# A change to a kernel

A Trainium2 kernel in raw Bass. Each change is traced through the code before it is run; then its result is given, and at the end why.

## The inputs

From the reference program:

~~~python
D_MODEL = 1024
BATCH = 1
SEQ = 512
DEPTH = 2
N_EVEN = (DEPTH + 1) // 2
N_ODD = DEPTH // 2
GDN_HEAD_DIM = 128
GDN_WIDTH = D_MODEL // 2
GDN_HEADS = GDN_WIDTH // GDN_HEAD_DIM
CONV_K = 4
CHUNK = 64
S5_WIDTH = D_MODEL - GDN_WIDTH
S5_GROUP = 16
S5_GROUPS = S5_WIDTH // S5_GROUP
S5_STATE = 64
SB_HEAD_DIM = 128
SB_HEADS = D_MODEL // SB_HEAD_DIM
QBLOCK = 128
FFN_HIDDEN = -(-8 * D_MODEL // (3 * 256)) * 256
EVEN_IN = 4 * GDN_WIDTH + 2 * GDN_HEADS + S5_WIDTH
NORM_EPS = 1e-6
kernel_name = "hybrid_gdn_s5_stickbreak_adaln"
~~~

The reference program's inputs, by name, type and shape:

~~~text
x: float32 [1, 512, 1024]
c: float32 [1, 1024]
ada_w: float32 [2, 1024, 6144]
ada_b: float32 [2, 6144]
norm_mix_w: float32 [2, 1024]
norm_ffn_w: float32 [2, 1024]
ffn_w_in: float32 [2, 1024, 5632]
ffn_w_out: float32 [2, 2816, 1024]
hy_w_in: float32 [1, 1024, 2568]
hy_conv_w: float32 [1, 4, 1536]
hy_a_log: float32 [1, 4]
hy_dt_bias: float32 [1, 4]
hy_head_norm_w: float32 [1, 128]
s5_lam_re: float32 [1, 32, 64]
s5_lam_im: float32 [1, 32, 64]
s5_log_dt: float32 [1, 32]
s5_b_re: float32 [1, 32, 64, 16]
s5_b_im: float32 [1, 32, 64, 16]
s5_c_re: float32 [1, 32, 16, 64]
s5_c_im: float32 [1, 32, 16, 64]
s5_d: float32 [1, 512]
s5_glu_w: float32 [1, 512, 512]
s5_glu_b: float32 [1, 512]
hy_w_out: float32 [1, 1024, 1024]
sb_w_in: float32 [1, 1024, 3072]
sb_w_out: float32 [1, 1024, 1024]
final_norm_w: float32 [1024]
~~~

## The kernel

This version passes the check below. Parts that the changes do not touch are left out, as marked.

~~~python
from contextlib import ExitStack
import numpy as np
import concourse.bass as bass
from concourse import mybir
F32 = mybir.dt.float32
F32R = mybir.dt.float32r
I32 = mybir.dt.int32
ALU = mybir.AluOpType
ACT = mybir.ActivationFunctionType
AX = mybir.AxisListType
P = 128
T = 512
D = 1024
KT = D // P
TT = T // P
# ... lines 16 to 20 left out
G, GH, GP = 32, 16, 64
PAIRS = G // 2
SC = 8
NC = T // SC
HALVES = (12, 10)
FT = sum(HALVES)
B_U, B_QKV, B_Z, B_GLU, B_OUT0, B_FF0 = 0, 4, 16, 20, 24, 32
# ... lines 28 to 49 left out
def trunk(nc, x, c, ada_w, ada_b, norm_mix_w, norm_ffn_w, ffn_w_in, ffn_w_out, hy_w_in, hy_conv_w,
# ... lines 51 to 54 left out
    with ctx:
        base = -(-nc.sbuf_base // 64) * 64
        def at(name, offset, shape, dt=F32):
            return nc.alloc_sbuf_tensor_at(name, shape, dt, offset=base + round(offset * KB))
# ... lines 59 to 62 left out
        hn_hi = at("hn_hi", 64, [P, KT, T], F32R)
        hn_lo = at("hn_lo", 80, [P, KT, T], F32R)
        ff_hi = at("ff_hi", 96, [P, 12, T], F32R)
        ff_lo = at("ff_lo", 120, [P, 12, T], F32R)
# ... lines 67 to 75 stand in the diff
        bb_re, bb_im = (at(n, 117 + i, [P, PAIRS, GH]) for i, n in enumerate(("bb_re", "bb_im")))
        w_ba = at("w_ba", 119, [P, KT, 8])
        w_ba_hi, w_ba_lo = at("w_ba_hi", 119.25, [P, KT, 8], F32R), at("w_ba_lo", 119.5, [P, KT, 8], F32R)
        u_perm = at("u_perm", 96, [P, 4, SC, NC])
        v_re = at("v_re", 120, [P, PAIRS, SC + 1, GH])
        v_im = at("v_im", 129, [P, PAIRS, SC + 1, GH])
# ... lines 82 to 88 left out
        v_t = at("v_t", 154, [P, PAIRS // 2, SC + 1, GH])
        wt_t = at("wt_t", 186, [P, 1024])
        turn_sin, turn_cos = at("turn_sin", 170, [P, PAIRS, NC]), at("turn_cos", 198.5, [P, PAIRS, NC])
        turn_t = at("turn_t", 202.5, [P, PAIRS, 32])
        scan_a, scan_b = at("scan_a", 178, [P, PAIRS, NC]), at("scan_b", 182, [P, PAIRS, NC])
        pw_re, pw_im = (at(n, 176.25 + 0.5625 * i, [P, SC + 1, PAIRS])
# ... lines 95 to 126 left out
        def small(name, shape, dt=F32):
# ... lines 128 to 130 left out
        ident, ones, triu, tril, below = (small(n, [P, P])
# ... lines 132 to 134 left out
        tmp = [small(f"tmp{i}", [P, T]) for i in range(2)]
        S = at("S", 194.5, [P, NH, P])
        sq = small("sq", [P, T])
        sq_sum = small("sq_sum", [P, T])
# ... lines 139 to 141 left out
        vb = small("vb", [P, 97])
        ada_bias = small("ada_bias", [P, 96])
        mod = small("mod", [P, 96])
        c_col, c_act = small("c_col", [P, 8]), small("c_act", [P, 8])
        n_scale = small("n_scale", [P, KT])
        cst = small("cst", [P, 2])
        ss, rstd = small("ss", [P, TT]), small("rstd", [P, TT])
# ... lines 149 to 155 left out
        turn_n, turn_m = small("turn_n", [P, 2, PAIRS]), small("turn_m", [P, 2, PAIRS])
        decay = small("decay", [P, PAIRS])
        lam = small("lam", [P, 12, PAIRS])
# ... lines 159 to 161 left out
        EPS_C, ONE_C = cst[:, 0:1], cst[:, 1:2]
        CONV, NMIX, NFFN, NFIN, S5D, GLUB, HNW = 0, 48, 64, 80, 88, 92, 96
        banks = ctx.enter_context(nc.psum_tensor("banks", [P, 8, T], F32))
        bank = [banks[:, i, :] for i in range(8)]
# ... lines 166 to 168 left out
        def sem(name):
            return ctx.enter_context(nc.semaphore(name))
# ... lines 171 to 173 left out
        x_in, vec_in, c_in, lam_in, bc_in, gdn_in = (sem(n) for n in (
            "x_loaded", "vectors_loaded", "c_loaded", "lambda_loaded", "b_and_c_loaded",
            "gdn_vectors_loaded"))
# ... lines 177 to 182 stand in the diff
        ada1_ld = [sem(f"ada1_loaded{s}") for s in range(2)]
        ada_used, mod_sum, mod_done = sem("ada_tiles_used"), sem("mod_summed"), sem("mod_ready")
        sq_done, sq_added, ss_done = sem("squares_ready"), sem("squares_added"), sem("mean_square_ready")
        sd_done, diag_done, rb_done = sem("norm_root_ready"), sem("norm_diag_ready"), sem("norm_rows_ready")
        h_scaled, hi_norm, hn_done = sem("h_scaled"), sem("hn_hi_done"), sem("hn_done")
        dve_step, act_step, pool_step = sem("dve_steps"), sem("act_steps"), sem("pool_steps")
        dt_done, lam_exp, lam_trig = (sem(n) for n in ("dt_ready", "lambda_angles", "lambda_trig"))
        lam_t, pw_done, c_t, c_done, bb_done, v_done, wt_done, wt_t_done, w_done = (sem(n) for n in (
# ... lines 191 to 220 left out
            "sb_scores_done", "sb_scores_copied", "sb_exp", "sb_softplus"))
        sb_spe, sb_hi, sb_lo, sb_c, sb_w, sb_p, sb_o, sbo_hi, sbo_done = (sem(n) for n in (
# ... lines 223 to 229 stand in the diff
        out_done, out_added = sem("even_last_heads_projected"), sem("last_heads_added")
        fin_t, fin_copied, out_sem = sem("output_turned"), sem("output_copied"), sem("output_stored")
# ... lines 232 to 255 left out
        def _(sp):
            def load_slot(n, s, views, first=False):
                if not first:
                    sp.wait_ge(lo_done, n - 1)
                for dst, src in views:
                    sp.dma_start(dst, src).then_inc(raw_in[s], 16)
            def cols(wt, col, k=KT, width=256):
                def views(s):
                    half = k // 2
                    dst = raw[s][:, 0:k * width].rearrange("p (k m) -> p k m", k=k)
                    src = wt[:, bass.ds(col, width)].rearrange("(k p) m -> p k m", p=P)
                    return [(dst[:, 0:half, :], src[:, 0:half, :]), (dst[:, half:k, :], src[:, half:k, :])]
                return views
            def ada0_tile(part, t):
                n = 8 * part + t
                if n >= 18:
                    sp.wait_ge(ada_used, n - 1)
                src = ada_w[0].rearrange("(p t) n -> p t n", t=8)[:, t, part * D:(part + 1) * D]
                sp.dma_start(ada0_in[n % 2][:, :], src).then_inc(ada0_ld[n % 2], 16)
            x_rows = x[0].rearrange("(t p) d -> p t d", p=P)
            for t in range(TT):
                sp.dma_start(x_tok[:, t, :], x_rows[:, t, :]).then_inc(x_in, 16)
            w = hy_w_in[0]
            U0 = 4 * W + 2 * NH
            for g in range(8):
                rows = ada_w[0].rearrange("(p t) n -> p t n", t=8)[:, 2 * (g % 4):2 * (g % 4) + 2, :]
                sp.dma_start(ada_first[g // 2][:, 2 * (g % 2):2 * (g % 2) + 2, :],
                             rows[:, :, (g // 4) * D:(g // 4 + 1) * D]).then_inc(first_ld[g], 16)
# ... lines 284 to 292 left out
            for n in range(4, 6):
                load_slot(n, n % 2, cols(w, 256 * (n - 2))(n % 2))
            sp.wait_ge(u_out, 64)
            sp.wait_ge(v_done, 1)
# ... lines 297 to 308 stand in the diff
            for part in range(2, 5):
                for t in range(8):
                    ada0_tile(part, t)
# ... lines 312 to 314 left out
            for i in range(SC):
                if i == 0:
                    sp.wait_ge(y_done, 4)
                sp.dma_start(y_dram[i].rearrange("(g h) c -> h g c", h=GH),
                             u_rows[i * GH:(i + 1) * GH, :, :]).then_inc(y_out, 16)
# ... lines 320 to 330 left out
            def ffn(layer, slot):
                first = 0
                for half, n_f in enumerate(HALVES):
                    def in_slots(i):
                        for s in range(2):
                            sp.wait_ge(lo_done, slot + 2 * i + s - 1)
                            dst = raw[s][:, :].rearrange("p (k two m) -> p k two m", k=KT, two=2)
# ... lines 338 to 374 left out
        def _(pe):
# ... lines 376 to 379 left out
            def gemm(b, s, j, rhs_hi, rhs_lo, k_tiles=KT, width=256, units=1, last_tile=None):
                mh = whi[s][:, 0:k_tiles * width].rearrange("p (k m) -> p k m", k=k_tiles)
                ml = wlo[s][:, 0:k_tiles * width].rearrange("p (k m) -> p k m", k=k_tiles)
                c0, c1 = j * P, (j + 1) * P
# ... lines 384 to 391 left out
            def four_blocks(slot, unit, rhs_hi, rhs_lo, k_tiles=KT, first=False):
                for s in range(2):
                    slot_ready(slot + s)
                    for j in range(2):
                        r = 2 * s + j
                        if not first:
                            pe.wait_ge(block_free, unit + r - 3)
                        gemm(r, s, j, rhs_hi, rhs_lo, k_tiles)
# ... lines 400 to 412 left out
            def norm(n, mods=()):
                def mod_columns(part):
                    for k in range(KT):
                        last = pe.matmul(bank[3][:, 8 * part + k:8 * part + k + 1],
                                         ada1_acc[:, (part % 3) * D + k * P:(part % 3) * D + (k + 1) * P],
                                         ones[:, 0:1], start=True, stop=True)
                    return last
                pe.wait_ge(sq_added, 8 * (n + 1))
                for c_ in range(TT):
                    last = pe.matmul(bank[6][:, c_:c_ + 1], sq_sum[:, c_ * P:(c_ + 1) * P],
                                     ones[:, 0:1], start=True, stop=True)
                last.then_inc(ss_done, 1)
                if mods:
                    pe.wait_ge(ada_used, 64)
                    mod_columns(mods[0])
                pe.wait_ge(diag_done, n + 1)
                pe.matmul(bank[6][:, :], ones[:, :], diag[:, :, :].rearrange("p c i -> p (c i)"),
                          start=True, stop=True).then_inc(rb_done, 1)
                for part in mods[1:]:
                    last = mod_columns(part)
                if mods:
                    last.then_inc(mod_sum, 1)
            def mod_parts(part, accs, n_used):
                for n, acc in enumerate(accs):
                    pe.wait_ge(ada_used, n_used[n])
# ... lines 438 to 447 left out
            pe.wait_ge(x_in, 16 * TT)
            for k in range(KT):
                b = k % 4
                if k >= 4:
                    pe.wait_ge(x_done, k - 3)
# ... lines 453 to 456 left out
                if k == 3:
                    pe.wait_ge(lam_exp, 1)
                    pe.wait_ge(c_raw_in, 16 * 4)
                    for part in range(2):
                        for q in range(4):
                            last = pe.transpose(bank[4 + part][:, q * P:(q + 1) * P], c_raw[:, part, q, :],
                                                ident[:, :])
                    last.then_inc(c_t, 1)
# ... lines 465 to 473 stand in the diff
            for k in range(KT):
                last = pass3(bank[5][0:8, :], w_ba_hi[:, k, :], w_ba_lo[:, k, :], hn_hi[:, k, :],
                             hn_lo[:, k, :], k == 0, k == KT - 1)
            last.then_inc(ba_rows, 1)
            slot_ready(1)
            for j in range(2):
                gemm(2 + j, 1, j, hn_hi, hn_lo)
            pe.wait_ge(ba_copied, 1)
            pe.wait_ge(mod_done, 1)
            for t in range(TT):
                last = pe.transpose(bank[7][:, 300 + 8 * t:308 + 8 * t], ba_row[:, t * P:(t + 1) * P],
# ... lines 485 to 490 stand in the diff
                b = 4 + q % 3
                if q >= 3:
                    pe.wait_ge(k_done, q - 2)
                i0, par = 4 * (q // 2), q % 2
                rows = slice(64 * par, 64 * par + 64)
# ... lines 496 to 520 left out
            pe.wait_ge(u_in, 16 * SC)
            for part in range(2):
                for hb in range(2):
                    b = 4 + 2 * part + hb
                    for r in range(8):
# ... lines 526 to 536 stand in the diff
                    pe.wait_ge(block_free, B_Z + 2 * s + j - 3)
                    gemm(2 * s + j, s, j, hn_hi, hn_lo)
            pe.wait_ge(p_done, 4)
            pe.wait_ge(scan_done, 1)
            pe.wait_ge(m_done, 16 * (SC - 1))
            for q in range(4):
                if q == 3:
                    mod_parts(2, ada0_acc, (24, 32))
                    pe.wait_ge(mod_done, 2)
                par, i0 = q // 2, 8 * (q % 2)
# ... lines 547 to 887 left out
        def _(act):
            count = [0]
            def step(ins):
                count[0] += 1
                ins.then_inc(act_step, 1)
                act.wait_ge(act_step, count[0])
            def norm_root(n):
                act.wait_ge(ss_done, n + 1)
                act.activation(rstd[:, :], bank[6][:, 0:TT], ACT.Sqrt, bias=EPS_C, scale=1.0 / D)\
                   .then_inc(sd_done, 1)
# ... lines 898 to 905 left out
            act.activation(lam_raw[:, 2, :].rearrange("i (two p) -> i two p", two=2),
                           lam_raw[:, 3, 0:2].unsqueeze(2).to_broadcast([16, 2, GP]), ACT.Exp).then_inc(dt_done, 1)
            for part, src in enumerate((s5_c_re, s5_c_im)):
                rows = src[0].rearrange("(q g) h p -> (g h) q p", q=4)
                for two in range(2):
                    act.dma_start(c_raw[:, part, :, 64 * two:64 * two + 64], rows).then_inc(c_raw_in, 16)
# ... lines 912 to 926 left out
            def c_parts():
                act.wait_ge(c_t, 1)
                for par in range(2):
                    rows = slice(64 * par, 64 * par + 64)
                    for dst, b, scale in ((c_re, 4, 1.0), (nc_re, 4, -1.0), (nc_im, 5, -1.0)):
                        src = bank[b].rearrange("p (i two h) -> p i two h", two=2, h=GH)[rows, :, par, :]
                        last = act.activation(dst[rows, :, :], src, ACT.Copy, scale=scale)
                last.then_inc(c_done, 1)
# ... lines 935 to 949 stand in the diff
                act.wait_ge(raw_in[s], raw_value(n))
                if not first:
                    act.wait_ge(block_done, 2 * (n - 1))
                act.activation(whi[s][:, 0:width], raw[s][:, 0:width], ACT.Copy).then_inc(hi_done, 1)
            def hi_at(n0, i, per, s, width=2048):
                act.wait_ge(raw_in[s], 32 * (n0 // 2 + 1) + 16 * per * i)
                act.wait_ge(block_done, 2 * (n0 - 1) + 2 * per * i)
                act.activation(whi[s][:, 0:width], raw[s][:, 0:width], ACT.Copy).then_inc(hi_done, 1)
            def raw_value(n):
                return 32 * (n // 2 + 1)
            def norm_hi(n, shift, tiles=range(KT)):
                for k in tiles:
                    act.wait_ge(h_scaled, 8 * n + k + 1)
                    act.activation(hn_hi[:, k, :], tmp[k % 2][:, :], ACT.Identity,
                                   bias=mod[:, shift + k:shift + k + 1]).then_inc(hi_norm, 1)
            def norm(n, shift):
                norm_root(n)
                norm_hi(n, shift)
            def square(value, n, m, i=None):
                at_ = m if i is None else m + 4 * i
                act.wait_ge(block_free, value)
# ... lines 971 to 977 stand in the diff
            act.wait_ge(gdn_in, 32)
            act.activation(neg_a[:, :], neg_a[:, :], ACT.Exp).then_inc(neg_a_done, 1)
            for r in range(4):
                act.wait_ge(block_done, B_U + r + 1)
                act.activation(u_perm[:, r, :, :], perm(bank[r]), ACT.Copy).then_inc(block_free, 1)
                if r % 2:
                    hi(2 + r // 2, r // 2)
            def qkv(i):
                def tap(r):
                    act.wait_ge(block_done, B_QKV + 4 * i + r + 1)
                    if i == 0 and r == 0:
                        act.wait_ge(u_out, 64)
                    w3 = vb[:, CONV + 36 + r + 4 * i:CONV + 37 + r + 4 * i]
                    act.activation(conv[:, i, r, :], bank[r], ACT.Identity, scale=w3).then_inc(conv_tap, 1)
                def silu(r):
                    act.wait_ge(block_free, B_QKV + 4 * i + r + 1)
                    act.activation(conv[:, i, r, :], conv[:, i, r, :], ACT.Silu).then_inc(silu_done, 1)
                tap(0)
                tap(1)
                silu(0)
                hi_at(4, i, 2, 0)
                tap(2)
                silu(1)
                tap(3)
                silu(2)
                hi_at(5, i, 2, 1)
# ... lines 1004 to 1009 stand in the diff
            act.activation(beta[:, :, :], ba[:, :, 0:NH], ACT.Sigmoid).then_inc(beta_done, 1)
# ... lines 1011 to 1018 left out
            act.activation(k_fac[:, :, :], k_fac[:, :, :], ACT.Exp)
# ... lines 1020 to 1026 stand in the diff
                act.wait_ge(p_sum, q + 1)
                dst = (s_re, s_im)[q // 2]
# ... lines 1029 to 1035 stand in the diff
                    act.wait_ge(block_done, B_Z + r + 1)
                    act.activation(z_act[:, r, :], bank[r], ACT.Silu).then_inc(block_free, 1)
                hi(10 + s, s, 1024)
            for q in range(4):
                act.wait_ge(y_sum, q + 1)
                act.activation(u_pair[:, 8 * (q % 2):8 * (q % 2) + 8, q // 2, :], bank[4 + q].rearrange("p (g c) -> p g c", c=NC),
                               ACT.Copy).then_inc(y_done, 1)
            z_silu(0)
            z_silu(1)
            def drain(name, hd, dst, func=ACT.Copy):
# ... lines 1046 to 1049 left out
            for hd in range(NH):
                for w_, name in enumerate(("q", "k")):
                    q, b, _ = gp(name, hd)
                    act.wait_ge(gdn_done, q + 1)
                    if hd > 0:
                        act.wait_ge(qk_red, 2 * hd - 1 + w_)
                    act.activation(tmp[w_][:, :], bank[b], ACT.Square).then_inc(qk_sq, 1)
                    drain(name, hd, (q_tok, k_tok)[w_])
                drain("v", hd, v_tok)
            act.wait_ge(qk_red, 2 * NH)
            act.activation(qk_rn[:, :, :, :], qk_ss[:, :, :, :], ACT.Sqrt, bias=EPS_C).then_inc(qk_root, 1)
# ... lines 1061 to 1073 left out
            for r in range(4):
# ... lines 1075 to 1077 left out
                act.activation(tmp[r % 2][:, :], bank[r], ACT.Sigmoid,
                               bias=vb[:, GLUB + r:GLUB + r + 1]).then_inc(block_free, 1)
# ... lines 1080 to 1152 left out
            def projected(p_, m):
# ... lines 1154 to 1156 left out
                if kind < 2:
                    act.activation(sb_qk[:, kind, n + j, :], bank[b], ACT.Copy,
                                   scale=float(P) ** -0.5 if kind == 0 else 1.0).then_inc(block_free, 1)
# ... lines 1160 to 1222 left out
            for m in range(KT):
# ... lines 1224 to 1227 left out
                act.wait_ge(sq_added, 8 * 3 + m)
                act.activation(sq[:, :], h[:, m, :], ACT.Square).then_inc(sq_done, 1)
# ... lines 1230 to 1234 left out
            act.activation(rstd[:, :], ss[:, :], ACT.Sqrt, bias=EPS_C, scale=1.0 / D).then_inc(sd_done, 1)
            act.wait_ge(fin_rstd, 1)
            act.activation(out_tok[:, 3, :], out_tok[:, 3, :], ACT.Copy, scale=rstd[:, 3:4]).then_inc(tok_act, 1)
        @block.vector
        def _(dve):
            count = [0]
            def step(ins):
                count[0] += 1
                ins.then_inc(dve_step, 1)
# ... lines 1244 to 1251 stand in the diff
            step(dve.tensor_copy(lam[:, 0:3, :], bank[5][:, 0:48].rearrange("p (n i) -> p n i", n=3)))
            step(TTO(L(3), L(1), L(2), MUL))
            step(TTO(L(2), L(0), L(2), MUL))
            step(TS(L(2), L(2), -87.0, 87.0, MAX, MIN))
# ... lines 1256 to 1274 left out
            TS(L(7), L(7), -PI_BELOW, PI_BELOW, MAX, MIN).then_inc(lam_exp, 1)
# ... lines 1276 to 1308 left out
            def ada0_tile(part, t):
                n = 8 * part + t
                acc = ada0_acc[part % 2]
                if n == 0:
                    dve.wait_ge(c_ready, 1)
                if t == 0 and part % 2 == 0 and part > 0:
                    dve.wait_ge(mod_sum, part // 2)
                if n < 16:
                    dve.wait_ge(first_ld[n // 2], 16)
                    src = ada_first[n // 4][:, n % 4, :]
                else:
                    dve.wait_ge(ada0_ld[n % 2], 16 * (n // 2 - 7))
                    src = ada0_in[n % 2][:, :]
                if t == 0:
                    TS(acc[:, :], src, c_act[:, t:t + 1], None, MUL).then_inc(ada_used, 1)
                else:
                    dve.wait_ge(ada_used, n)
                    STT(acc[:, :], src, c_act[:, t:t + 1], acc[:, :], MUL, ADD)\
                        .then_inc(ada_used, 1)
            def mod_parts(n, part, parts=2):
# ... lines 1329 to 1331 left out
                TTO(mod[:, c_], bank[b][:, c_], ada_bias[:, c_], ADD).then_inc(mod_done, 1)
            def add_square(n, k):
                dve.wait_ge(sq_done if n else x_done, (8 * (n - 1) + k + 1) if n else k + 1)
                TTO(sq_sum[:, :], sq_sum[:, :], sq[:, :], ADD).then_inc(sq_added, 1)
# ... lines 1336 to 1343 left out
            def norm_diag(n):
                dve.wait_ge(sd_done, n + 1)
                step(dve.reciprocal(rstd[:, :], rstd[:, :]))
                TTO(diag[:, :, :], ident[:, :].unsqueeze(1).to_broadcast([P, TT, P]), bc(rstd[:, :], P), MUL)\
                    .then_inc(diag_done, 1)
            def norm_apply(n, scale_w, shift, slot=None):
                dve.wait_ge(mod_done, (1, 3, 4, 5)[n])
                step(STT(n_scale[:, :], mod[:, shift + 8:shift + 16], 1.0, vb[:, scale_w:scale_w + 8],
                         ADD, MUL))
                if slot is not None:
                    lo_half(slot, 0)
                dve.wait_ge(rb_done, n + 1)
                def scaled(k):
                    if k >= 2:
                        dve.wait_ge(hn_done, 8 * n + k - 1)
                    STT(tmp[k % 2][:, :], h[:, k, :], n_scale[:, k:k + 1], bank[6], MUL, MUL)\
                        .then_inc(h_scaled, 1)
                def rest(k):
                    dve.wait_ge(hi_norm, 8 * n + k + 1)
                    STT(hn_lo[:, k, :], tmp[k % 2][:, :], mod[:, shift + k:shift + k + 1],
                        hn_hi[:, k, :].bitcast(F32), ADD, SUB).then_inc(hn_done, 1)
                for k in range(KT):
                    scaled(k)
# ... lines 1367 to 1381 stand in the diff
            dve.tensor_copy(vb[:, :], bank[7][:, 192:289]).then_inc(vec_ready, 1)
            dve.wait_ge(pw_done, 1)
            dve.wait_ge(bc_in, 16 * 4)
            f_re = f_co[:, 0, :].unsqueeze(2).to_broadcast([P, PAIRS, GH])
# ... lines 1386 to 1389 left out
            step(TTO(bb_re[:, :, :], bb_re[:, :, :], t0, SUB))
            step(TTO(t0, b_re[:, :, :], f_im, MUL))
            step(TTO(bb_im[:, :, :], b_im[:, :, :], f_re, MUL))
# ... lines 1393 to 1406 stand in the diff
            def w_rows(part, half):
                a_, b_, dst, op = ((pr, pi, wt_re, SUB), (pi, pr, wt_im, ADD))[part]
                ii = slice(8 * half, 8 * half + 8)
                def b4(x_):
                    return x_[:, ii, :].unsqueeze(2).to_broadcast([P, 8, SC, GH])
                def p4(x_):
                    return x_[:, ii, :].unsqueeze(3).to_broadcast([P, 8, SC, GH])
                d_ = dst[:, ii, :, :]
                t_ = wt_t[:, :].rearrange("p (i j h) -> p i j h", i=8, j=SC)
                step(TTO(t_, b4(bb_im), p4(b_), MUL))
                step(TTO(d_, b4(bb_re), p4(a_), MUL))
                last = TTO(d_, d_, t_, op)
                if half:
# ... lines 1420 to 1429 stand in the diff
            dve.wait_ge(neg_a_done, 1)
            a4 = ba[:, :, NH:2 * NH]
            step(TTO(a4, a4, dt_b[:, :].unsqueeze(1).to_broadcast([P, TT, NH]), ADD))
            step(TS(g_t[0][:, :, :], a4, -1.0, None, MUL))
            TTO(g_t[0][:, :, :], g_t[0][:, :, :], a4, MAX).then_inc(g_abs, 1)
            def states_turned(at_):
                c_, s_ = turn_cos[:, :, :], turn_sin[:, :, :]
                re, im, a, b = s_re[:, :, :], s_im[:, :, :], scan_a[:, :, :], scan_b[:, :, :]
                def scans(dst, src, lo_):
                    for i in range(lo_, lo_ + 8):
                        last = dve.tensor_tensor_scan(dst[:, i, :], decay[:, i:i + 1].to_broadcast([P, NC]),
                                                      src[:, i, :], 0.0, MUL, ADD)
# ... lines 1442 to 1448 stand in the diff
                    step(TTO(a, a, b, ADD))
                elif at_ == 2:
                    step(TTO(b, re, s_, MUL))
                    step(TTO(re, im, c_, MUL))
                elif at_ == 3:
                    step(TTO(im, re, b, SUB))
                    scans(s_re, scan_a, 0)
                elif at_ == 4:
                    scans(s_re, scan_a, 8)
                elif at_ == 5:
                    scans(scan_b, s_im, 0)
                elif at_ == 6:
                    scans(scan_b, s_im, 8)
                elif at_ == 7:
                    step(TTO(a, b, s_, MUL))
                    step(TTO(im, b, c_, MUL))
                elif at_ == 8:
                    step(TTO(b, re, s_, MUL))
                    step(TTO(im, im, b, ADD))
                elif at_ == 9:
# ... lines 1469 to 1475 stand in the diff
                    w_ = CONV + 12 * (3 - s) + 4 * i + r
                    d_ = conv[:, i, r, s:T]
                    last = STT(d_, bank[r][:, 0:T - s], vb[:, w_:w_ + 1], d_, MUL, ADD)
                    if s < 3:
                        step(last)
                last.then_inc(block_free, 1)
                if r == 1:
# ... lines 1483 to 1494 stand in the diff
                neg_a[:, :].unsqueeze(1).to_broadcast([P, TT, NH]), MUL, MUL).then_inc(g_done, 1)
            dve.wait_ge(gc_sum, 1)
            step(dve.tensor_copy(gc[:, :, :], bank[7][:, 340:356].rearrange("p (c n) -> p c n", c=TT)))
# ... lines 1498 to 1510 stand in the diff
            mod_parts(1, 2)
            for part in range(4, 6):
                for t in range(8):
                    ada0_tile(part, t)
# ... lines 1515 to 1527 left out
            for hd in range(NH):
                for w_ in range(2):
                    dve.wait_ge(qk_sq, 2 * hd + w_ + 1)
# ... lines 1531 to 1774 left out
        def _(pool):
            count = [0]
            def step(ins):
                count[0] += 1
                ins.then_inc(pool_step, 1)
                pool.wait_ge(pool_step, count[0])
            MUL, ADD, SUB = ALU.mult, ALU.add, ALU.subtract
# ... lines 1782 to 1788 left out
            select(ident[:, :], [[-1, P]], 0, 1, ALU.not_equal, 1.0).then_inc(consts, 1)
# ... lines 1790 to 1804 left out
            pool.memset(pw_im[:, 0, :], 0.0).then_inc(pw0_done, 1)
            pool.wait_ge(pw0_done, 1)
            for par in range(2):
                rows = slice(64 * par, 64 * par + 64)
                for dst, src in ((b_re, s5_b_re), (b_im, s5_b_im)):
                    pool.dma_start(dst[rows, :, :], src[0].rearrange("(i two) p h -> two p i h", two=2)[par])\
                        .then_inc(bc_in, 16)
            pool.dma_start(w_ba[:, :, :], hy_w_in[0][:, 4 * W:4 * W + 8].rearrange("(k p) n -> p k n", p=P))\
                .then_inc(ba_in, 16)
# ... lines 1814 to 1878 stand in the diff
                pool.tensor_tensor(kd_tok[:, hd, :, :], k_tok[:, hd, :, :], bc(k_fac[:, :, hd], P), MUL)\
# ... lines 1880 to 1888 left out
            for hd in range(NH):
# ... lines 1890 to 1893 left out
                pool.tensor_tensor(DaT[:, hd, :, :], LT[:, hd, :, :],
                                   bd16[:, :].unsqueeze(1).to_broadcast([P, TT, P]), MUL).then_inc(dat_done, 1)
            for half in range(2):
                with pool.Fori(1, 5) as i:
                    for s in range(2):
                        pool.wait_ge(ada_used, 45 + 8 * half + s + 2 * i)
# ... lines 1900 to 1921 left out
~~~

## The check

Each version is built for the chip and then run in the instruction-level simulator with its race detector on. The run must end, and the outputs must be finite and agree with the reference within bounds. A version can fail by a data race, a semaphore race, a deadlock, NaN or inf, wrong values, a read of memory that it has not written, or a refusal by the build. The simulator fills memory that was never written with NaN and refuses most reads of bytes that still belong to an earlier tile. The race detector takes semaphore waits and drains, with what follows from them, as order. Queue order serves between TensorE's matmuls and transposes, except in the row-tile case below; on another engine it does not order a compute instruction's write after an earlier compute instruction's read, whatever the distance. It also counts as data races, when nothing orders them, two engines on one PSUM bank and 32-partition quadrant, reads included; two matmuls from different row tiles of one tiling mode into one bank and quadrant; and two Pool instructions in which different Q7 cores both read or both write the same 16 partitions, the cores being counted from each operand's start partition. A wait on an engine's compute instruction covers its earlier compute instructions. Most reads of SBUF or PSUM bytes last written under another tensor's name are refused, padding included.

## Change 1, to the kernel above

~~~diff
--- before.py
+++ after.py
@@ -67,9 +67,11 @@
         ada1_in = [at(f"ada1_in{s}", 144 + 12 * s, [P, 3072]) for s in range(2)]
         ada1_acc = at("ada1_acc", 168, [P, 3072])
         x_tok = at("x_tok", 64, [P, TT, D])
+        tmp_sq = at("tmp_sq", 116, [P, D])
+        x_n = at("x_n", 120, [P, KT, T])
         lam_raw = at("lam_raw", 182, [16, 4, P])
         ada_first = [at(f"ada_first{g}", o, [P, 4, D]) for g, o in enumerate((48, 96, 138, 80))]
-        w_in = at("w_in", 104, [P, 2, PAIRS, P])
+        w_in = [at(f"w_in{n}", o, [P, PAIRS // 2, P]) for n, o in enumerate((112, 116, 186, 194.5))]
         b_re, b_im = (at(n, 112 + i, [P, PAIRS, GH]) for i, n in enumerate(("b_re", "b_im")))
         c_re, nc_re, nc_im = (at(n, 114 + i, [P, PAIRS, GH])
                               for i, n in enumerate(("c_re", "nc_re", "nc_im")))
@@ -177,6 +179,7 @@
         consts = sem("constants_ready")
         vec_t, vec_ready, c_ready = sem("vectors_turned"), sem("vectors_ready"), sem("c_ready")
         x_t, x_done = sem("x_turned"), sem("x_copied")
+        xn_tok, xn_t, xn_done = sem("x_normed"), sem("x_normed_turned"), sem("x_normed_copied")
         ada0_ld = [sem(f"ada0_loaded{s}") for s in range(2)]
         first_ld = [sem(f"ada_first{g}_loaded") for g in range(8)]
         ba_rows, ba_copied = sem("ba_rows_summed"), sem("ba_rows_copied")
@@ -223,7 +226,7 @@
             "sb_log", "sb_softplus_hi", "sb_softplus_split", "sb_sums_done", "sb_exponents",
             "sb_weights", "sb_values_done", "sb_out_hi", "sb_out_ready"))
         pw0_done, neg_a_done = sem("power_zero_set"), sem("decay_rates_ready")
-        turn_done, c_raw_in = sem("turn_tables_ready"), sem("c_raw_loaded")
+        c_raw_in = sem("c_raw_loaded")
         sb_abs, cons_r = sem("sb_abs"), sem("rounded_constants")
         g_abs, g_ln, beta_done, qk_red, o_red, oz_done, glu_hi = (sem(n) for n in (
             "decay_input_abs", "softplus_log", "beta_ready", "qk_squares_summed", "o_squares_summed", "o_gated", "glu_product_hi"))
@@ -297,12 +300,12 @@
             for j in range(SC):
                 sp.dma_start(u_rows[j * GH:(j + 1) * GH, :, :],
                              u_dram[j].rearrange("(g h) c -> h g c", h=GH)).then_inc(u_in, 16)
+            for n in range(6, 8):
+                load_slot(n, n % 2, cols(w, 256 * (n - 2))(n % 2))
             sp.wait_ge(k_done, 8)
             for j in range(1, SC):
                 sp.dma_start(m_in[j * GH:(j + 1) * GH, :, j * GH:P],
                              m_in[0:GH, :, 0:P - j * GH]).then_inc(m_done, 16)
-            for n in range(6, 8):
-                load_slot(n, n % 2, cols(w, 256 * (n - 2))(n % 2))
             load_slot(8, 0, cols(w, 256 * 6)(0))
             load_slot(9, 1, cols(w, 256 * 7)(1))
             sp.wait_ge(scan_done, 1)
@@ -465,9 +468,18 @@
             pe.wait_ge(vec_in, 16 * 8)
             pe.transpose(bank[7][:, 96:192], vec_a[:, :], ident[0:96, 0:96])
             pe.transpose(bank[7][:, 192:289], vec_b[:, :], ident[0:97, 0:97]).then_inc(vec_t, 1)
-            norm(0)
+            for k in range(KT):
+                pe.wait_ge(xn_tok, TT)
+                pe.wait_ge(x_done, min(KT, k + 5))
+                if k >= 4:
+                    pe.wait_ge(xn_done, k - 3)
+                for t in range(TT):
+                    last = pe.transpose(bank[k % 4][:, t * P:(t + 1) * P], x_tok[:, t, k * P:(k + 1) * P],
+                                        ident[:, :])
+                last.then_inc(xn_t, 1)
             pe.wait_ge(vec_ready, 1)
             mod_parts(0, ada0_acc, (8, 16))
+            pe.wait_ge(xn_done, KT)
             as_tiles_come(0, B_U, 0, (0, 1), lambda w_: w_[:, :].rearrange("p (k two m) -> p k two m", k=KT, two=2))
             pe.wait_ge(c_done, 1)
             pe.wait_ge(ba_split, 2)
@@ -485,6 +497,7 @@
                                     ident[0:8, 0:8])
             last.then_inc(ba_sum, 1)
             four_blocks(2, B_QKV, hn_hi, hn_lo)
+            four_blocks(4, B_QKV + 4, hn_hi, hn_lo)
             pe.wait_ge(bb_done, 1)
             pe.wait_ge(v_done, 1)
             for q in range(8):
@@ -526,11 +539,10 @@
                         for par in range(2):
                             i = 8 * hb + r
                             last = pe.matmul(bank[b][64 * par:64 * par + 64, r * NC:(r + 1) * NC],
-                                             w_in[:, part, i, 64 * par:64 * par + 64],
+                                             w_in[2 * part + hb][:, r, 64 * par:64 * par + 64],
                                              u_rows[:, 2 * i + par, :], start=True, stop=True)
                     last.then_inc(p_sum, 1)
-            with pe.Fori(1, 3) as i:
-                four_blocks(2 + 2 * i, B_QKV + 4 * i, hn_hi, hn_lo)
+            four_blocks(6, B_QKV + 8, hn_hi, hn_lo)
             def z_blocks(s):
                 slot_ready(8 + s)
                 for j in range(2):
@@ -935,15 +947,25 @@
             act.wait_ge(lam_exp, 1)
             act.activation(lam[:, 11, :], lam[:, 8, :], ACT.Sin)
             act.activation(lam[:, 10, :], lam[:, 7, :], ACT.Sin).then_inc(lam_trig, 1)
+            def squares(t):
+                act.wait_ge(x_in, 16 * TT)
+                return act.activation(tmp_sq[:, :], x_tok[:, t, :], ACT.Square, accum_out=ss[:, t:t + 1])
+            for t in range(TT):
+                last = squares(t)
+            last.then_inc(ss_done, 1)
             for k in range(KT):
                 act.wait_ge(x_t, k + 1)
-                act.activation(h[:, k, :], bank[k % 4], ACT.Copy)
-                if k > 0:
-                    act.wait_ge(sq_added, k)
-                act.activation(sq[:, :], bank[k % 4], ACT.Square).then_inc(x_done, 1)
+                act.activation(h[:, k, :], bank[k % 4], ACT.Copy).then_inc(x_done, 1)
                 if k == 3:
                     c_parts()
-            norm_root(0)
+            act.wait_ge(ss_done, 1)
+            act.activation(rstd[:, :], ss[:, :], ACT.Sqrt, bias=EPS_C, scale=1.0 / D).then_inc(sd_done, 1)
+            act.wait_ge(diag_done, 1)
+            for t in range(TT):
+                act.activation(x_tok[:, t, :], x_tok[:, t, :], ACT.Copy, scale=rstd[:, t:t + 1]).then_inc(xn_tok, 1)
+            for k in range(KT):
+                act.wait_ge(xn_t, k + 1)
+                act.activation(x_n[:, k, :], bank[k % 4], ACT.Copy).then_inc(xn_done, 1)
             act.wait_ge(ba_in, 16)
             act.activation(w_ba_hi[:, :, :], w_ba[:, :, :], ACT.Copy).then_inc(ba_split, 1)
             def hi(n, s, width=2048, first=False):
@@ -971,7 +993,10 @@
                 act.wait_ge(sq_added, 8 * n + at_)
                 act.activation(sq[:, :], h[:, at_, :], ACT.Square).then_inc(sq_done, 1)
             hi(0, 0, first=True)
-            norm_hi(0, 0)
+            act.wait_ge(h_scaled, 1)
+            for k in range(KT):
+                act.activation(hn_hi[:, k, :], x_n[:, k, :], ACT.Identity, bias=mod[:, k:k + 1],
+                               scale=n_scale[:, k:k + 1]).then_inc(hi_norm, 1)
             hi(1, 1, first=True)
             act.wait_ge(ba_rows, 1)
             act.activation(ba_row[:, :], bank[5][0:8, :], ACT.Copy).then_inc(ba_copied, 1)
@@ -1004,6 +1029,7 @@
                 silu(3)
             act.preload_act_table(ACT.Silu)
             qkv(0)
+            qkv(1)
             act.wait_ge(g_abs, 1)
             step(act.activation(g_t[0][:, :, :], g_t[0][:, :, :], ACT.Exp, scale=-1.0))
             act.activation(g_t[0][:, :, :], g_t[0][:, :, :], ACT.Ln, bias=ONE_C).then_inc(g_ln, 1)
@@ -1020,7 +1046,7 @@
             act.activation(s_fac[:, :, :], s_fac[:, :, :], ACT.Exp).then_inc(gates, 1)
             for q in range(8):
                 act.wait_ge(wt_t_done, q + 1)
-                act.activation(w_in[:, q // 4, 4 * (q % 4):4 * (q % 4) + 4, :],
+                act.activation(w_in[q // 2][:, 4 * (q % 2):4 * (q % 2) + 4, :],
                                bank[4 + q % 3].rearrange("p (i m) -> p i m", i=4), ACT.Copy)\
                    .then_inc(w_done, 1)
             for q in range(4):
@@ -1029,7 +1055,6 @@
                 act.activation(dst[:, 8 * (q % 2):8 * (q % 2) + 8, :],
                                bank[4 + q].rearrange("p (i c) -> p i c", c=NC), ACT.Copy).then_inc(p_done, 1)
             act.preload_act_table(ACT.Silu)
-            qkv(1)
             qkv(2)
             def z_silu(s):
                 for r in (2 * s, 2 * s + 1):
@@ -1244,8 +1269,6 @@
                 dve.wait_ge(dve_step, count[0])
             TTO, TS, STT = dve.tensor_tensor, dve.tensor_scalar, dve.scalar_tensor_tensor
             MUL, ADD, SUB, MAX, MIN = ALU.mult, ALU.add, ALU.subtract, ALU.max, ALU.min
-            dve.memset(sq_sum[:, :], 0.0).then_inc(dve_step, 1)
-            count[0] += 1
             def L(i):
                 return lam[:, i, :]
             dve.wait_ge(lam_t, 1)
@@ -1367,15 +1390,17 @@
                     if k >= 1:
                         rest(k - 1)
                 rest(KT - 1)
-                if n > 0:
-                    dve.memset(sq_sum[:, :], 0.0)
+                dve.memset(sq_sum[:, :], 0.0)
                 if slot is not None:
                     lo_half(slot, 1).then_inc(lo_done, 1)
             def norm(n, scale_w, shift, slot=None):
                 norm_diag(n)
                 norm_apply(n, scale_w, shift, slot)
-            for k in range(KT):
-                add_square(0, k)
+            for k in range(4):
+                ada0_tile(0, k)
+            dve.wait_ge(sd_done, 1)
+            dve.reciprocal(rstd[:, :], rstd[:, :]).then_inc(diag_done, 1)
+            for k in range(4, KT):
                 ada0_tile(0, k)
             dve.wait_ge(vec_t, 1)
             dve.tensor_copy(ada_bias[:, :], bank[7][:, 96:192])
@@ -1393,14 +1418,22 @@
             TTO(bb_im[:, :, :], bb_im[:, :, :], t0, ADD).then_inc(bb_done, 1)
             for t in range(4):
                 ada0_tile(1, t)
-            norm_diag(0)
             for t in range(4, 8):
                 ada0_tile(1, t)
             dve.wait_ge(ba_split, 1)
             TTO(w_ba_lo[:, :, :], w_ba[:, :, :], w_ba_hi[:, :, :].bitcast(F32), SUB).then_inc(ba_split, 1)
             lo(0, 0)
             mod_parts(0, 0)
-            norm_apply(0, NMIX, 0)
+            step(STT(n_scale[:, :], mod[:, 8:16], 1.0, vb[:, NMIX:NMIX + 8], ADD, MUL))
+            dve.wait_ge(xn_done, KT)
+            for k in range(KT):
+                if k >= 2:
+                    dve.wait_ge(hn_done, k - 1)
+                TS(tmp[k % 2][:, :], x_n[:, k, :], n_scale[:, k:k + 1], mod[:, k:k + 1], MUL, ADD)\
+                    .then_inc(h_scaled, 1)
+                dve.wait_ge(hi_norm, k + 1)
+                dve.wait_ge(h_scaled, k + 1)
+                TTO(hn_lo[:, k, :], tmp[k % 2][:, :], hn_hi[:, k, :].bitcast(F32), SUB).then_inc(hn_done, 1)
             lo(1, 1)
             pr = pw_re[:, 0:SC, :][:, ::-1, :].rearrange("p k i -> p i k")
             pi = pw_im[:, 0:SC, :][:, ::-1, :].rearrange("p k i -> p i k")
@@ -1420,10 +1453,60 @@
                     last.then_inc(wt_done, 1)
                 else:
                     step(last)
-            w_rows(0, 0)
+            def v_rows(which, half):
+                ii = slice(8 * half, 8 * half + 8)
+                def c4(x_):
+                    return x_[:, ii, :].unsqueeze(2).to_broadcast([P, 8, SC + 1, GH])
+                def p4(x_):
+                    return x_[:, :, ii].rearrange("p k i -> p i k").unsqueeze(3).to_broadcast([P, 8, SC + 1, GH])
+                dst, a_, b_ = ((v_re, c_re, nc_im), (v_im, nc_im, nc_re))[which]
+                t_, d_ = v_t[:, :, :, :], dst[:, ii, :, :]
+                dve.wait_ge(c_done, 1)
+                step(TTO(t_, c4(b_), p4(pw_im), MUL))
+                step(TTO(d_, c4(a_), p4(pw_re), MUL))
+                last = TTO(d_, d_, t_, ADD)
+                if which and half:
+                    last.then_inc(v_done, 1)
+                else:
+                    step(last)
+            def doubled(src):
+                t_c, t_s = turn_m[:, 0, :], turn_m[:, 1, :]
+                step(TTO(t_c, src[:, 1, :], src[:, 1, :], MUL))
+                step(TTO(t_s, src[:, 0, :], src[:, 1, :], MUL))
+                step(TTO(turn_n[:, 0, :], src[:, 0, :], src[:, 0, :], MUL))
+                step(TTO(turn_n[:, 1, :], t_s, t_s, ADD))
+                step(TTO(turn_n[:, 0, :], turn_n[:, 0, :], t_c, SUB))
+            def turn_tables():
+                step(TTO(decay[:, :], lam[:, 6, :], lam[:, 6, :], MUL))
+                step(TTO(decay[:, :], decay[:, :], decay[:, :], MUL))
+                step(TTO(decay[:, :], decay[:, :], decay[:, :], MUL))
+                doubled(lam[:, 10:12, :])
+                doubled(turn_n)
+                doubled(turn_n)
+                dve.memset(turn_cos[:, :, 0], 1.0)
+                step(dve.memset(turn_sin[:, :, 0], 0.0))
+                n = 1
+                while n < NC:
+                    shape = [P, PAIRS, n]
+                    c_, s_ = (turn_n[:, q, :].unsqueeze(2).to_broadcast(shape) for q in range(2))
+                    c0, s0 = turn_cos[:, :, 0:n], turn_sin[:, :, 0:n]
+                    c1, s1 = turn_cos[:, :, n:2 * n], turn_sin[:, :, n:2 * n]
+                    w_ = turn_t[:, :, 0:n]
+                    step(TTO(w_, s0, s_, MUL))
+                    step(TTO(c1, c0, c_, MUL))
+                    step(TTO(c1, c1, w_, SUB))
+                    step(TTO(w_, c0, s_, MUL))
+                    step(TTO(s1, s0, c_, MUL))
+                    step(TTO(s1, s1, w_, ADD))
+                    n *= 2
+                    if n < NC:
+                        doubled(turn_n)
+            v_rows(0, 0)
+            v_rows(0, 1)
             lo(2, 0)
-            w_rows(0, 1)
             lo(3, 1)
+            v_rows(1, 0)
+            v_rows(1, 1)
             dve.wait_ge(ba_sum, 1)
             step(dve.tensor_copy(ba[:, :, :], bank[7][:, 300:332].rearrange("p (c n) -> p c n", c=TT)))
             dve.wait_ge(gdn_in, 32)
@@ -1442,7 +1525,6 @@
                     step(last)
                 if at_ == 0:
                     dve.wait_ge(p_done, 4)
-                    dve.wait_ge(turn_done, 1)
                     step(TTO(a, re, c_, MUL))
                 elif at_ == 1:
                     step(TTO(b, im, s_, MUL))
@@ -1469,7 +1551,7 @@
                     step(TTO(b, re, c_, MUL))
                 elif at_ == 10:
                     TTO(re, b, a, SUB).then_inc(scan_done, 1)
-                    dve.memset(sq_sum[:, :], 0.0)
+                    dve.memset(sq_sum[:, :], 0.0).then_inc(sq_added, 8)
             def conv_block(i, r):
                 dve.wait_ge(conv_tap, 4 * i + r + 1)
                 for s in range(1, 4):
@@ -1483,12 +1565,16 @@
                     lo(4 + 2 * i, 0)
                 if r == 3:
                     lo(5 + 2 * i, 1)
-            conv_block(0, 0)
+            for r in range(4):
+                conv_block(0, r)
+            w_rows(0, 0)
+            w_rows(0, 1)
+            conv_block(1, 0)
             w_rows(1, 0)
-            conv_block(0, 1)
+            conv_block(1, 1)
+            conv_block(1, 2)
+            conv_block(1, 3)
             w_rows(1, 1)
-            conv_block(0, 2)
-            conv_block(0, 3)
             dve.wait_ge(g_ln, 1)
             step(STT(g_t[1][:, :, :], a4, 0.0, g_t[0][:, :, :], MAX, ADD))
             STT(g_log[:, :, :], g_t[1][:, :, :], -1.0,
@@ -1498,13 +1584,20 @@
             dve.tensor_copy(s_fac[:, :, :], bank[7][:, 356:372].rearrange("p (c n) -> p c n", c=TT))
             TTO(k_fac[:, :, :], bank[7][:, 356:372].rearrange("p (c n) -> p c n", c=TT), gc[:, :, :], SUB)\
                 .then_inc(gc_diff, 1)
-            for i in range(1, 3):
-                for r in range(4):
-                    if i == 1 and r == 0:
-                        states_turned(0)
-                    conv_block(i, r)
-                    for at_ in ((1, 2), (3,), (4, 5), (6,), (7,), (8,), (9, 10), ())[4 * i + r - 4]:
-                        states_turned(at_)
+            turn_tables()
+            states_turned(0)
+            states_turned(1)
+            states_turned(2)
+            conv_block(2, 0)
+            for at_ in (3, 4, 5):
+                states_turned(at_)
+            conv_block(2, 1)
+            for at_ in (6, 7, 8):
+                states_turned(at_)
+            conv_block(2, 2)
+            for at_ in (9, 10):
+                states_turned(at_)
+            conv_block(2, 3)
             for part in range(2, 4):
                 for t in range(8):
                     ada0_tile(part, t)
@@ -1814,65 +1907,8 @@
             pool.dma_start(neg_a[:, :], hy_a_log.to_broadcast([P, NH]))\
                 .then_inc(gdn_in, 16)
             pool.dma_start(dt_b[:, :], hy_dt_bias.to_broadcast([P, NH])).then_inc(gdn_in, 16)
-            pool.wait_ge(c_done, 1)
-            pool.wait_ge(pw_done, 1)
-            for half in range(2):
-                ii = slice(8 * half, 8 * half + 8)
-                def c4(x_):
-                    return x_[:, ii, :].unsqueeze(2).to_broadcast([P, 8, SC + 1, GH])
-                def p4(x_):
-                    return x_[:, :, ii].rearrange("p k i -> p i k").unsqueeze(3).to_broadcast([P, 8, SC + 1, GH])
-                t_ = v_t[:, :, :, :]
-                for dst, a_, b_ in ((v_re, c_re, nc_im), (v_im, nc_im, nc_re)):
-                    d_ = dst[:, ii, :, :]
-                    pool.tensor_tensor(t_, c4(b_), p4(pw_im), MUL)
-                    step(pool.tensor_tensor(d_, c4(a_), p4(pw_re), MUL))
-                    last = pool.tensor_tensor(d_, d_, t_, ADD)
-                    if dst is v_im and half:
-                        last.then_inc(v_done, 1)
-                    else:
-                        step(last)
-            pool.wait_ge(hn_done, 8)
-            pool.wait_ge(v_done, 1)
+            pool.wait_ge(ada_used, 12)
             pool.memset(m_in[:, :, :], 0.0).then_inc(m_zero, 1)
-            tt = pool.tensor_tensor
-            step(tt(decay[:, :], lam[:, 6, :], lam[:, 6, :], MUL))
-            step(tt(decay[:, :], decay[:, :], decay[:, :], MUL))
-            tt(decay[:, :], decay[:, :], decay[:, :], MUL)
-            def doubled(src):
-                t_c, t_s = turn_m[:, 0, :], turn_m[:, 1, :]
-                step(tt(t_c, src[:, 1, :], src[:, 1, :], MUL))
-                step(tt(t_s, src[:, 0, :], src[:, 1, :], MUL))
-                step(tt(turn_n[:, 0, :], src[:, 0, :], src[:, 0, :], MUL))
-                step(tt(turn_n[:, 1, :], t_s, t_s, ADD))
-                step(tt(turn_n[:, 0, :], turn_n[:, 0, :], t_c, SUB))
-            doubled(lam[:, 10:12, :])
-            doubled(turn_n)
-            doubled(turn_n)
-            pool.wait_ge(c_t, 1)
-            pool.wait_ge(ss_done, 1)
-            pool.wait_ge(hn_done, 8)
-            pool.memset(turn_cos[:, :, 0], 1.0)
-            step(pool.memset(turn_sin[:, :, 0], 0.0))
-            n = 1
-            while n < NC:
-                shape = [P, PAIRS, n]
-                c_, s_ = (turn_n[:, q, :].unsqueeze(2).to_broadcast(shape) for q in range(2))
-                c0, s0 = turn_cos[:, :, 0:n], turn_sin[:, :, 0:n]
-                c1, s1 = turn_cos[:, :, n:2 * n], turn_sin[:, :, n:2 * n]
-                w_ = turn_t[:, :, 0:n]
-                step(tt(w_, s0, s_, MUL))
-                step(tt(c1, c0, c_, MUL))
-                step(tt(c1, c1, w_, SUB))
-                step(tt(w_, c0, s_, MUL))
-                step(tt(s1, s0, c_, MUL))
-                last = tt(s1, s1, w_, ADD)
-                n *= 2
-                if n < NC:
-                    step(last)
-                    doubled(turn_n)
-                else:
-                    last.then_inc(turn_done, 1)
             pool.wait_ge(gates, 1)
             for hd in range(NH):
                 pool.wait_ge(qn_done, hd + 1)
~~~

### Trace

1. Hunks in order.
 - Allocation: new `tmp_sq` (116, [P,1024]) and `x_n` (120, [P,8,512]). `w_in` becomes four 4 KiB pieces at 112, 116, 186 and 194.5.
 - Semaphores: `xn_tok`, `xn_t`, `xn_done` added; `turn_done` dropped.
 - SP: slots 6 and 7 are loaded before the `k_done` wait.
 - PE: `norm(0)` is replaced by transposes of the scaled `x_tok` into banks 0-3, plus an `xn_done` wait. `four_blocks(4, ...)` moves up, the `w_in` index changes, and `four_blocks(6, ...)` replaces the loop.
 - ACT: squares of `x_tok` rows go into `tmp_sq` with `accum_out=ss`. `x_done` sits on the copy, `rstd` comes from `ss`, and there is in-place scaling, copies to `x_n`, and `hn_hi` from `x_n`. `qkv(1)` moves up and the `w_in` copy index changes.
 - DVE: the first memset and `add_square(0, k)` go. A reciprocal increments `diag_done`, `hn_lo` comes from `x_n`, and `v_rows` and `turn_tables` arrive. The order of `conv_block`, `w_rows` and `states_turned` changes, and a memset gives `sq_added` 8.
 - Pool: V and turn tables are removed, and the `m_in` memset waits for `ada_used` 12.

2. Bytes of `tmp_sq`. 1024 fp32 values are 4 KiB, so it covers 116 to 120 KiB. Other names in that span are `nc_im` at 116, `bb_re` at 117, `bb_im` at 118, `w_ba` at 119 (8*8*4 = 256 bytes), `w_ba_hi` at 119.25 and `w_ba_lo` at 119.5. Each needs an order against the four writes in `squares(t)`.

3. `bb_re` and `bb_im`. DVE writes them after `dve.wait_ge(sd_done, 1)`. ACT issues that Sqrt after its own wait on `ss_done`, which the last square increments. A wait on an engine's compute instruction covers its earlier compute instructions, so these close.

4. `w_ba_hi` and `w_ba_lo`. ACT writes the first after the squares, past `act.wait_ge(ss_done, 1)`. DVE writes the second after `ba_split` 1. Both close.

5. `w_ba` itself. Its writer is `pool.dma_start(w_ba[:, :, :], ...).then_inc(ba_in, 16)`, issued early in the Pool block.
 - Does ACT wait for it before the squares? The squares wait for `x_in` 16*4 and follow the `lam_exp` wait. `act.wait_ge(ba_in, 16)` stands only after the squares, the `h` copies and the `x_n` copies. The Trainium skill's DMA page ("DMA: Bandwidth & Descriptors") says the ordering available is the full completion count of that DMA's semaphore, and nothing orders DMAs across engines. `x_in` therefore says nothing about `w_ba`.
 - Does Pool wait for the squares before issuing? The printed wait just ahead is `pw0_done`, met by Pool's own memset. Lines 1790 to 1804 are left out. The removed Pool text waited for `c_done`, `ss_done` and `c_t` only later, past this DMA, and needed no square before it. No printed line supplies an order.

6. Consequence of step 5. Two writers, ACT and a DMA, touch 119 to 119.25 KiB on all partitions with nothing between them. `x_tok` is 2 MiB in four DMAs while `w_ba` is 32 KiB, so the load may well land first. The squares then overwrite it, and `act.activation(w_ba_hi, w_ba, ...)` would read bytes last written under `tmp_sq`. In the other timing the bytes are right, but the two writes stay unordered. This is a data race at the second of the two accesses.

7. `nc_im` at 116. ACT writes it in `c_parts`, after the squares on the same engine, and nothing reads `tmp_sq`. No cross-engine question arises.

8. `x_tok` in place. The PE reads for `h` are covered by `x_t` 8, waited in the copy loop. The new PE reads wait for `xn_tok` 4. `hn_hi` lies over `x_tok` (64 to 80) and is written after ACT waited for `xn_t` 8. Closed.

9. Banks 0-3 for the second transposes. At k=0 PE waits for `x_done` 5, so bank 0's second user (k=4) is copied. At k=3 it waits for 8. At k=4 it also needs `xn_done` 1, and at k=7 `xn_done` 4. The projections wait for `xn_done` 8. Closed.

10. `x_n` covers 120 to 136, and `v_re`/`v_im` cover 120 to 138. `v_rows` comes after the loop with `hi_norm` up to 8 (ACT's reads) and `h_scaled` up to 8 (DVE's own reads). Closed. `ada_first[2]` starts at 138, so it does not overlap.

11. `w_in[1]` at 116 to 120 overlies `bb_re` and `bb_im`, which `w_rows(1, half)` reads. ACT copies q=2 and 3 there after `gates`. DVE does `w_rows(1, 1)` before incrementing `gc_diff`; ACT's wait for that lies in left-out lines. `w_in[2]` lies exactly over `wt_t`, whose last use is the same `w_rows(1, 1)`. No fault shows.

12. Counts after removing `norm(0)`.
 - `ss_done` gets 1 from the squares, `sd_done` 1, `diag_done` 1. `h_scaled`, `hi_norm` and `hn_done` get 8 each, and `sq_added` gets 8 from the memset in `states_turned(10)`. These match the later formulas.
 - `rb_done` was incremented once inside PE's `norm`. Nothing in the replacement increments it.
 - `norm_apply(1, ...)` still runs `dve.wait_ge(rb_done, n + 1)`, which is 2. PE's `norm(1)` brings it to 1. The next increment is in `norm(2)`, behind `sq_added` 24, which needs DVE past this point. DVE would stop in the second norm: a deadlock, much later in the run than step 5.

13. Remaining places.
 - The moved slots 6 and 7 wait for `lo_done` 5 and 6. DVE supplies these from `conv_block(0, 1)` and `conv_block(0, 3)`, which do not depend on `k_done`.
 - The `m_in` memset waits for `ada_used` 12; its address is left out.
 - The turn tables and their readers are now both on DVE with steps between. Closed.

14. Weighing. Two faults stand: the unordered writes to `w_ba` and `tmp_sq` in the opening phase, and the missing `rb_done` increment at the second norm. The first is met earlier. Its only escape is an unseen Pool wait, which the later Pool waits make unlikely. The second fault makes a pass very unlikely in any case. The forecast is a data race at 119 KiB, with the deadlock behind it.

Verdict before the run: it fails with a data race (chance of passing: 3 in 100).

### Result

The version failed with a data race.

~~~text
RaceCondition: Single-core race (core 0)
WRITE(tmp_sq_64) without proper synchronization with prior op WRITE(w_ba_82) that updates w_ba_loaded to 16, but this WRITE only waited on w_ba_loaded >= 0. The prior op is SDMA packets on SWDGE queue 0 (qPoolDynamic) engines 0,1,2,3,4,5,6,7,8,9,10,11,12,13,14,15 (#4 on engine 0).
Prior Instruction I-9176 :  PL DMACopy out=[dt.float32@w_ba_82_set:[[64, 128], [8, 8], [1, 8]]] in=[dt.float32@in_hy_w_in_dram_set+2048:[[2568, 128], [328704, 8], [1, 8]]] queue=qPoolDynamic mode=Copy oob_is_err=True cce_op=AluOpType.bypass single_packet=False ant_dge_precooked=False  update:S[w_ba_loaded]+=16
Current Instruction I-5943 : ACT Activation wait:S[x_loaded]>=64 out=[dt.float32@tmp_sq_64_set:[[1024, 128], [1, 1024]], dt.float32@ss_180_set:[[4, 128], [1, 1]]] in=[dt.float32@x_tok_63_set:[[4096, 128], [1, 1024]], 0, 1, 0] func=ActivationFunctionType.Square 
~~~

## Trying a fix

Steps 5 and 6 found this: `tmp_sq_64` against `w_ba_82`, with `w_ba_loaded` waited to 0, not 16. Pool must wait for `ss_done`; an ACT wait would destroy `w_ba`. Step 12's `rb_done` increment is restored, as is the dropped `mod_done` wait before `n_scale`.

~~~diff
--- before.py
+++ after.py
@@ -467,5 +467,5 @@
                     last.then_inc(c_t, 1)
             pe.wait_ge(vec_in, 16 * 8)
-            pe.transpose(bank[7][:, 96:192], vec_a[:, :], ident[0:96, 0:96])
+            pe.transpose(bank[7][:, 96:192], vec_a[:, :], ident[0:96, 0:96]).then_inc(rb_done, 1)
             pe.transpose(bank[7][:, 192:289], vec_b[:, :], ident[0:97, 0:97]).then_inc(vec_t, 1)
             for k in range(KT):
@@ -1425,4 +1425,5 @@
             lo(0, 0)
             mod_parts(0, 0)
+            dve.wait_ge(mod_done, 1)
             step(STT(n_scale[:, :], mod[:, 8:16], 1.0, vb[:, NMIX:NMIX + 8], ADD, MUL))
             dve.wait_ge(xn_done, KT)
@@ -1903,4 +1904,5 @@
                     pool.dma_start(dst[rows, :, :], src[0].rearrange("(i two) p h -> two p i h", two=2)[par])\
                         .then_inc(bc_in, 16)
+            pool.wait_ge(ss_done, 1)
             pool.dma_start(w_ba[:, :, :], hy_w_in[0][:, 4 * W:4 * W + 8].rearrange("(k p) n -> p k n", p=P))\
                 .then_inc(ba_in, 16)
~~~

The last square's `ss_done` covers all four writes of `tmp_sq` before the `w_ba` DMA is issued, and the squares need nothing that Pool issues later. The early PE increment gives `rb_done` 2 at the second norm. The DVE wait orders `mod` and `vb` before their read. The risks are addresses in left-out lines, chiefly under `x_n`, `w_in[3]` and `m_in`, and the unwaited repeated writes of `tmp_sq`. A pass is somewhat more likely than not. Chance of passing: 62 in 100.

The patched version failed with a data race.

~~~text
RaceCondition: Single-core race (core 0)
WRITE(tmp_sq_64) without proper synchronization with prior op WRITE(tmp_sq_64) which is Activation instruction #21, but this WRITE is only synchronized with Activation instructions through #5.
Prior Instruction I-5943 : ACT Activation wait:S[x_loaded]>=64 out=[dt.float32@tmp_sq_64_set:[[1024, 128], [1, 1024]], dt.float32@ss_180_set:[[4, 128], [1, 1]]] in=[dt.float32@x_tok_63_set:[[4096, 128], [1, 1024]], 0, 1, 0] func=ActivationFunctionType.Square 
Current Instruction I-5945 : ACT Activation wait:S[x_loaded]>=64 out=[dt.float32@tmp_sq_64_set:[[1024, 128], [1, 1024]], dt.float32@ss_180_set+1:[[4, 128], [1, 1]]] in=[dt.float32@x_tok_63_set+1024:[[4096, 128], [1, 1024]], 0, 1, 0] func=ActivationFunctionType.Square 
~~~

### A second try, on top of the first

The first try's race on `w_ba_82` no longer shows; another, which it hid, does. The prior op is I-5943, the square with `ss` column 0; the current one is I-5945, with column 1. Both write all of `tmp_sq_64`. The write is synchronized only through Activation instruction #5, while the prior is #21: `squares(t)` waits only for `x_in`, and queue order on ACT orders nothing here. The change set it off by giving four squares one scratch tile. Each rewrite needs a completion wait. The same slip stands in `c_parts`: `nc_im` at 116 lies over `tmp_sq`, and `c_t` does not imply that the last square finished, since PE reaches it without an `x_done` wait. ACT's own `step` separates the squares, and a `ss_done` wait covers the last before `c_parts`.

~~~diff
--- before.py
+++ after.py
@@ -951,7 +951,8 @@
                 act.wait_ge(x_in, 16 * TT)
                 return act.activation(tmp_sq[:, :], x_tok[:, t, :], ACT.Square, accum_out=ss[:, t:t + 1])
-            for t in range(TT):
-                last = squares(t)
-            last.then_inc(ss_done, 1)
+            for t in range(TT - 1):
+                step(squares(t))
+            squares(TT - 1).then_inc(ss_done, 1)
+            act.wait_ge(ss_done, 1)
             for k in range(KT):
                 act.wait_ge(x_t, k + 1)
~~~

Each square now starts after the one before it has completed, and every later ACT write over `tmp_sq` follows the last. `ss_done` still totals 1 here, and `step` numbers its own waits, so three more increments are safe unless a left-out line expects absolute `act_step` values. No circular wait arises. Addresses in left-out lines under the moved work remain the main risk. A pass is more likely than not. Chance of passing: 66 in 100.

The patched version passed the check.

The run confirms that all the patched lines together pass, not on a chip; no hunk was tested alone, and `rb_done`, `mod_done` and `nc_im` were never reported. The patch cures both reported races and keeps the change. It makes each square wait for the one before it, and holds the `w_ba` load, with the `neg_a` and `dt_b` loads behind it, until they end. That this closes no circle of waits rested partly on left-out lines.

## Why change 1 failed

Two rules decide. An access that is to come after a DMA's write is ordered by that DMA's full completion count, as the Trainium skill's "DMA: Bandwidth & Descriptors" states, and four DMAs of `x_tok` say nothing about a fifth transfer. The other direction serves too: Pool can wait for the squares before it issues the DMA, as the patch does. And on ACT, queue order does not order two writes of the same bytes: the second run shows the check asking for a wait there too.

Before the change, `sq` was rewritten only after `act.wait_ge(sq_added, k)`, which followed the earlier square. The address of `sq` is in left-out lines, but that version passed the check.

A chip could be harmed by the first fault (not run). If the DMA lands before a square, the last KiB of the squares replaces the `w_ba` weights, and ACT then splits squares into `w_ba_hi`. If it lands after the last square, the weights are intact. Nothing chooses between them. Between the squares the order is of less weight, since nothing reads `tmp_sq`.

The trace in hindsight. The forecast was right, by the reported cause. Steps 5 and 6 decided it.

Step 14, "Two faults stand", is false: there are more. The second run shows the squares unordered among themselves, which no step examined. Step 7 closes `nc_im` because it comes "after the squares on the same engine", which is not an order for a rewrite of the same bytes.

The removed `norm_apply(0, ...)` also held `dve.wait_ge(mod_done, (1, 3, 4, 5)[n])`; after `mod_parts(0, 0)` the new `step(STT(n_scale...` read `mod` with no wait. The skill's VectorE page measured stale reads in pairs of DVE instructions with no wait; not run here.

Step 2's "Other names in that span are" is incomplete: `ff_hi` (96 to 120) and `w_in[1]` (116 to 120) also lie there.

The first result settles step 5's doubt about unseen Pool lines. Step 12's `rb_done` deadlock, not run, rests partly on left-out calls of the later norms. The patched version supplies the missing increment from a PE transpose.

To carry over. When a scratch buffer is placed at a fixed address, list every name in its byte range, and for each one filled by a DMA find an order, such as a wait for that DMA's full completion count before the scratch write, or a wait for the last scratch access on the issuing engine before the DMA. Which one is right depends on whether the loaded bytes are still to be read. When several instructions share the buffer, find an order between each two writes of the same bytes, even if nothing reads them; on an engine other than TensorE this check wants a wait or an explicit drain for it. When a helper call is replaced by inline code, list the waits and increments that go with it.
